# A change to a kernel

A Trainium2 kernel in Tile for eight cores. Each change is traced through the code before it is run; then its result is given, and at the end why.

## The inputs

From the reference program:

~~~python
D_MODEL = 1024
BATCH = 1
SEQ = 1024
DEPTH = 1
D_RNN = D_MODEL
RNN_HEADS = 8
RNN_BLOCK = D_RNN // RNN_HEADS
RNN_CONV = 4
RG_C = 8.0
ATT_HEADS = 8
HEAD_DIM = 128
ATT_WIDTH = ATT_HEADS * HEAD_DIM
Q_BLOCK = 128
D_FF = 3 * D_MODEL
FFN_CONV = 3
EPS = 1e-6
IN_SPLITS = (D_RNN, D_RNN, ATT_WIDTH, ATT_WIDTH, ATT_WIDTH, D_MODEL, D_MODEL)
D_IN = sum(IN_SPLITS)
kernel_name = "hybrid_rglru_stickbreak_adaln_convffn"
_drawn_inputs = setup_float32
def setup_float32(seed: int = 0) -> dict:
    key = jax.random.key(0)
    ks = jax.random.split(key, 24)
    n = jax.random.normal
    L, D = DEPTH, D_MODEL
    u = jax.random.uniform(ks[10], (L, D_RNN), minval=0.9, maxval=0.999)
    a0 = u ** (1.0 / RG_C)
    lam = jnp.log(a0) - jnp.log1p(-a0)
    return {
        "x": n(ks[0], (BATCH, SEQ, D), jnp.float32),
        "c": n(ks[1], (BATCH, D), jnp.float32),
        "ada_w": n(ks[2], (L, D, 6 * D), jnp.float32) * (0.5 * D ** -0.5),
        "ada_b": n(ks[3], (L, 6 * D), jnp.float32) * 0.01,
        "norm1_g": 1.0 + 0.05 * n(ks[4], (L, D), jnp.float32),
        "w_in": n(ks[5], (L, D, D_IN), jnp.float32) * D ** -0.5,
        "conv_w": n(ks[6], (L, RNN_CONV, D_RNN), jnp.float32) * RNN_CONV ** -0.5,
        "conv_b": n(ks[7], (L, D_RNN), jnp.float32) * 0.01,
        "rg_wa": n(ks[8], (L, RNN_HEADS, RNN_BLOCK, RNN_BLOCK), jnp.float32) * RNN_BLOCK ** -0.5,
        "rg_ba": n(ks[9], (L, D_RNN), jnp.float32) * 0.01,
        "rg_wx": n(ks[11], (L, RNN_HEADS, RNN_BLOCK, RNN_BLOCK), jnp.float32) * RNN_BLOCK ** -0.5,
        "rg_bx": n(ks[12], (L, D_RNN), jnp.float32) * 0.01,
        "rg_lambda": lam.astype(jnp.float32),
        "q_norm_g": 1.0 + 0.05 * n(ks[13], (L, HEAD_DIM), jnp.float32),
        "k_norm_g": 1.0 + 0.05 * n(ks[14], (L, HEAD_DIM), jnp.float32),
        "w_out": n(ks[15], (L, D, D), jnp.float32) * D ** -0.5,
        "norm2_g": 1.0 + 0.05 * n(ks[16], (L, D), jnp.float32),
        "ffn_up": n(ks[17], (L, D, 2 * D_FF), jnp.float32) * D ** -0.5,
        "ffn_conv_w": n(ks[18], (L, FFN_CONV, 2 * D_FF), jnp.float32) * FFN_CONV ** -0.5,
        "ffn_conv_b": n(ks[19], (L, 2 * D_FF), jnp.float32) * 0.01,
        "ffn_down": n(ks[20], (L, D_FF, D), jnp.float32) * D_FF ** -0.5,
    }
def setup_float32(seed=0):
    import zlib
    import numpy as np
    out = dict(_drawn_inputs(seed))
    spreads = {}
    factors = {'ada_b': 2.856,
     'conv_b': 5.451,
     'rg_ba': 64.0,
     'rg_bx': 25.317,
     'q_norm_g': 8.0,
     'k_norm_g': 8.0,
     'ffn_conv_b': 8.0}
    for name, (base, spread) in spreads.items():
        noise = np.random.default_rng([zlib.crc32(name.encode()), seed]).standard_normal(out[name].shape)
        drawn = base * np.exp(spread * noise) if base else spread * noise
        out[name] = __import__('jax').numpy.asarray(drawn.astype(out[name].dtype))
    for name, factor in factors.items():
        out[name] = (out[name] * factor).astype(out[name].dtype)
    return out
def setup_inputs():
    return {k: jnp.asarray(v).astype(jnp.bfloat16) for k, v in setup_float32(0).items()}
~~~

## The kernel

This version passes the check below.

~~~python
from concourse import mybir, bass
from concourse.masks import make_identity
G = [list(range(8))]
BF = mybir.dt.bfloat16
F32 = mybir.dt.float32
AF = mybir.ActivationFunctionType
ALU = mybir.AluOpType
AX = mybir.AxisListType
ET = mybir.EngineType
ALLC = ("core_a", "core_b", "hbm")
EPS = 1e-6
SYNC = mybir.DependencyInfo(mybir.DependencyClass.Sync, mybir.DependencyReason.DATA)
def input_shard_spec():
    return {
        "c": (None, ALLC),
        "ada_w": (None, ALLC, None),
        "conv_w": (None, None, ALLC),
        "conv_b": (None, ALLC),
        "rg_wa": (None, ALLC, None, None),
        "rg_ba": (None, ALLC),
        "rg_wx": (None, ALLC, None, None),
        "rg_bx": (None, ALLC),
        "rg_lambda": (None, ALLC),
    }
def kernel(tc, ins, outs):
    nc = tc.nc
    V, S, P, T, SY = nc.vector, nc.scalar, nc.gpsimd, nc.tensor, nc.sync
    def gate(load, after):
        tc.add_manual_dep(load.ins, after.ins.name, SYNC, reason="hold the load back")
    def bcast(pairs, pat, kind, stream):
        dsts = [d for d, _ in pairs]
        with tc.collective(replica_groups=G, shared_outs=dsts, sems=len(pairs), stream=stream) as cc:
            incs = [cc.remote_dma_broadcast_einops(d, s, remote_sem=cc.sems[i], **{kind: pat})
                    for i, (d, s) in enumerate(pairs)]
            for i, d in enumerate(dsts):
                cc.wait_inc(cc.sems[i], incs[i], acquire=[d])
    with tc.sbuf_pool(name="cst", bufs=1) as cst, \
         tc.sbuf_pool(name="wts", bufs=1) as wts, \
         tc.sbuf_pool(name="act", bufs=1) as act, \
         tc.sbuf_pool(name="wk", bufs=2) as wk, \
         tc.psum_pool(name="big", bufs=6) as pbig, \
         tc.psum_pool(name="tp", bufs=2) as ptp:
        def bank(nm, shape=None):
            return pbig.tile(shape or [128, 512], F32, name=nm, tag="b")
        cT = cst.tile([128, 1], BF, name="cT")
        S.dma_start(out=cT[:], in_=ins["c"][0, :].rearrange("(p f) -> p f", f=1))
        aw = wts.tile([128, 6144], BF, name="aw", tag="aw")
        SY.dma_start(out=aw[:, 0:2048], in_=ins["ada_w"][0, :, 0:2048])
        xv = ins["x"][0].rearrange("(t p) f -> p t f", p=128)
        xa = [wts.tile([128, 4, 1024], BF, name="xa%d" % i, tag="wd%d" % i) for i in range(2)]
        for t in range(4):
            SY.dma_start(out=xa[0][:, t, :], in_=xv[:, t, :])
        pid = nc.sync.partition_id()
        erows = cst.tile([64, 128], BF, name="erows")
        S.dma_start(out=erows[0:48, :], in_=ins["ada_b"][0, :].rearrange("(j p) -> j p", p=128))
        S.dma_start(out=erows[48:56, :], in_=ins["norm1_g"][0, :].rearrange("(j p) -> j p", p=128))
        S.dma_start(out=erows[56:64, :], in_=ins["norm2_g"][0, :].rearrange("(j p) -> j p", p=128))
        win = wts.tile([128, 8, 896], BF, name="win", tag="win")
        wi = ins["w_in"][0].rearrange("(k p) f -> p k f", p=128)
        def load_win(s):
            return SY.dma_start(out=win[:, :, s * 128 : (s + 1) * 128], in_=wi[:, :, bass.ds(pid * 128 + s * 1024, 128)])
        for t in range(4):
            SY.dma_start(out=xa[1][:, t, :], in_=xv[:, 4 + t, :])
        load_win(0)
        load_win(2)
        frows = cst.tile([10, 128], BF, name="frows")
        SY.dma_start(out=frows[0:4, :], in_=ins["conv_w"][0])
        for i, n in enumerate(["conv_b", "rg_ba", "rg_bx", "rg_lambda", "q_norm_g", "k_norm_g"]):
            SY.dma_start(out=frows[4 + i : 5 + i, :], in_=ins[n][:])
        rgw = wts.tile([128, 2, 128], BF, name="rgw")
        SY.dma_start(out=rgw[:, 0, :], in_=ins["rg_wa"][0, 0])
        SY.dma_start(out=rgw[:, 1, :], in_=ins["rg_wx"][0, 0])
        for n in (3, 4, 1, 5, 6):
            load_win(n)
        mhalf = cst.tile([128, 8], F32, name="mhalf")
        V.memset(mhalf[:], -0.5)
        onec = cst.tile([128, 1], BF, name="onec")
        V.memset(onec[:], 1.0)
        idf = cst.tile([128, 128], F32, name="idf")
        make_identity(nc, idf[:])
        idb = cst.tile([128, 128], BF, name="idb")
        P.tensor_copy(idb[:], idf[:])
        mneg = cst.tile([128, 128], BF, name="mneg")
        P.memset(mneg[:], 0.0)
        P.affine_select(out=mneg[:], in_=mneg[:], compare_op=ALU.is_gt, fill=1e30, base=0,
                        pattern=[[-1, 128]], channel_multiplier=1)
        ones64 = cst.tile([64, 128], F32, name="ones64")
        V.memset(ones64[:], 1.0)
        modp = cst.tile([128, 48], F32, name="modp")
        modr2 = cst.tile([128, 8, 32], F32, name="modr2")
        mods = cst.tile([128, 48], F32, name="mods")
        modr1 = cst.tile([128, 8, 16], F32, name="modr1")
        A1 = cst.tile([128, 8], F32, name="A1")
        ecol = cst.tile([128, 64], F32, name="ecol")
        pm = ptp.tile([128, 48], F32, name="pm", tag="tp")
        for j in range(16):
            T.matmul(pm[:, j : j + 1], lhsT=aw[:, j * 128 : (j + 1) * 128], rhs=cT[:], start=True, stop=True)
        V.tensor_copy(modp[:, 0:16], pm[:, 0:16])
        bcast([(modr1[:], modp[:, 0:16])], "R p f -> S p R f", "repeat", "m")
        pe_e = ptp.tile([128, 64], BF, name="pe_e", tag="tp")
        T.transpose(pe_e[:], erows[:], idb[0:64, 0:64])
        V.tensor_copy(ecol[:], pe_e[:])
        hT = [[act.tile([128, 4, 512], BF, name="hT%d%d" % (h, i), tag="hT%d%d" % (h, i)) for i in range(2)] for h in range(2)]
        ss = cst.tile([128, 8], F32, name="ss")
        rs = cst.tile([128, 8], F32, name="rs")
        pts = [[pbig.tile([128, 2, 512], BF, name="pts", tag="b") for _ in range(4)], None]
        def norm1_sq(t):
            g = slice(t, t + 1)
            xt = xa[t // 4][:, t % 4, :]
            sq = wk.tile([128, 1024], BF, name="sq", tag="aT")
            if t not in (1, 3):
                S.activation(sq[:], xt, AF.Square, accum_out=ss[:, g])
            else:
                V.scalar_tensor_tensor(sq[:], xt, 1.0, xt, op0=ALU.mult, op1=ALU.mult, accum_out=ss[:, g])
            P.tensor_scalar(rs[:, g], ss[:, g], 1.0 / 1024, EPS, op0=ALU.mult, op1=ALU.add)
            P.tensor_tensor(rs[:, g], rs[:, g], mhalf[:, 0:1], op=ALU.pow)
        def norm1_tr(t):
            h, c0 = t // 4, (t % 4) * 128
            xn = wk.tile([128, 1024], BF, name="xn", tag="at")
            V.tensor_scalar(xn[:], xa[h][:, t % 4, :], rs[:, t : t + 1], None, op0=ALU.mult)
            for k in range(8):
                T.transpose(pts[h][k // 2][:, k % 2, c0 : c0 + 128], xn[:, k * 128 : (k + 1) * 128], idb[:])
        def norm1_fold():
            V.tensor_reduce(mods[:, 0:16], modr1[:].rearrange("p r f -> p f r"), axis=AX.X, op=ALU.add)
            V.tensor_tensor(mods[:, 0:16], mods[:, 0:16], ecol[:, 0:16], op=ALU.add)
            V.scalar_tensor_tensor(A1[:], mods[:, 8:16], 1.0, ecol[:, 48:56], op0=ALU.add, op1=ALU.mult)
        def norm1_out(h):
            for k in range(8):
                o, i_ = hT[h][k // 4][:, k % 4, :], pts[h][k // 2][:, k % 2, :]
                if (k // 2) % 2 == 0:
                    V.tensor_scalar(o, i_, A1[:, k : k + 1], mods[:, k : k + 1], op0=ALU.mult, op1=ALU.add)
                else:
                    S.activation(o, i_, AF.Identity, scale=A1[:, k : k + 1], bias=mods[:, k : k + 1])
        fcol = cst.tile([128, 10], F32, name="fcol")
        cb, lam = fcol[:, 4:5], fcol[:, 7:8]
        dg = cst.tile([128, 4, 128], BF, name="dg")
        sp = cst.tile([128, 1], F32, name="sp")
        spc = cst.tile([128, 2], F32, name="spc")
        hb = cst.tile([128, 2], F32, name="hb")
        gqk = cst.tile([128, 1], F32, name="gqk")
        def small_cols():
            pf = ptp.tile([128, 10], BF, name="pf", tag="tp")
            T.transpose(pf[:], frows[:], idb[0:10, 0:10])
            V.tensor_copy(fcol[:], pf[:])
            for k in range(4):
                V.tensor_scalar(dg[:, k, :], idb[:], fcol[:, k : k + 1], None, op0=ALU.mult)
            S.activation(sp[:], lam, AF.Softplus, scale=-1.0)
            V.tensor_scalar(spc[:, 0:1], sp[:], -4.0, None, op0=ALU.mult)
            V.tensor_scalar(spc[:, 1:2], sp[:], 4.0, None, op0=ALU.mult)
            V.tensor_scalar(hb[:], fcol[:, 5:7], 0.5, None, op0=ALU.mult)
            V.scalar_tensor_tensor(gqk[:], fcol[:, 8:9], -(128.0 ** -0.5), fcol[:, 9:10], op0=ALU.mult, op1=ALU.mult)
        def projT(s, h, nm):
            ps = bank(nm)
            for k in (0, 1, 4, 5, 2, 3, 6, 7):
                T.matmul(ps[:], lhsT=win[:, k, s * 128 : (s + 1) * 128], rhs=hT[h][k // 4][:, k % 4, :],
                         start=(k == 0), stop=(k == 7))
            return ps
        xr = act.tile([128, 1028], BF, name="xr")
        V.memset(xr[:, 0:4], 0.0)
        xc = act.tile([128, 1024], BF, name="xc")
        hs = act.tile([128, 1024], BF, name="hs")
        gy = act.tile([128, 1024], BF, name="gy")
        aas, ths, tis = [None, None], [None, None], [None, None]
        dum = cst.tile([1, 2], F32, name="dum")
        def preload(func):
            S.activation(dum[:, 0:1], onec[0:1, :], func)
        def half(h):
            return slice(h * 512, h * 512 + 512)
        xps, qps = {}, {}
        def xr_mm(h):
            xps[h] = projT(0, h, "p_xr")
        def xr_copy(h):
            V.tensor_copy(xr[:, 4 + h * 512 : 516 + h * 512], xps[h][:])
        def conv(h):
            pc = bank("pc")
            for k in range(4):
                T.matmul(pc[:], lhsT=dg[:, k, :], rhs=xr[:, 1 + k + h * 512 : 513 + k + h * 512], start=(k == 0), stop=(k == 3))
            V.tensor_scalar(xc[:, half(h)], pc[:], cb, None, op0=ALU.add)
        def rgates(h):
            pr = bank("p_r")
            T.matmul(pr[:], lhsT=rgw[:, 0, :], rhs=xc[:, half(h)], start=True, stop=True)
            tr = wk.tile([128, 512], F32, name="tr", tag="tr")
            S.activation(tr[:], pr[:], AF.Tanh, scale=0.5, bias=hb[:, 0:1])
            pi = bank("p_i")
            T.matmul(pi[:], lhsT=rgw[:, 1, :], rhs=xc[:, half(h)], start=True, stop=True)
            ti = wk.tile([128, 512], F32, name="ti", tag="ti")
            aa = wk.tile([128, 512], F32, name="aa", tag="aa")
            S.activation(aa[:], tr[:], AF.Exp, scale=spc[:, 0:1], bias=spc[:, 0:1])
            th = wk.tile([128, 512], F32, name="th", tag="th")
            S.activation(th[:], tr[:], AF.Tanh, scale=spc[:, 1:2], bias=spc[:, 1:2])
            S.activation(ti[:], pi[:], AF.Tanh, scale=0.5, bias=hb[:, 1:2])
            a2 = wk.tile([128, 512], F32, name="a2", tag="a2")
            V.tensor_tensor(a2[:], aa[:], aa[:], op=ALU.mult)
            V.scalar_tensor_tensor(th[:], a2[:], 1.0, th[:], op0=ALU.add, op1=ALU.mult)
            V.scalar_tensor_tensor(ti[:], ti[:], 1.0, xc[:, half(h)], op0=ALU.add, op1=ALU.mult)
            aas[h], ths[h], tis[h] = aa, th, ti
        def rsqrt(h):
            S.activation(ths[h][:], ths[h][:], AF.Sqrt, scale=0.0625)
        def rscan_mul(h):
            V.tensor_tensor(tis[h][:], ths[h][:], tis[h][:], op=ALU.mult)
        def rscan_h(h):
            V.tensor_tensor_scan(hs[:, half(h)], aas[h][:], tis[h][:], 0.0 if h == 0 else hs[:, 511:512], op0=ALU.mult, op1=ALU.add)
        def rscan(h):
            rscan_mul(h)
            rscan_h(h)
        yps = {}
        def yr_part(h):
            ps = projT(1, h, "p_yr")
            yps[h] = ps
        def yr_act(h):
            S.activation(gy[:, half(h)], yps[h][:], AF.Gelu_apprx_tanh)
            V.tensor_tensor(gy[:, half(h)], gy[:, half(h)], hs[:, half(h)], op=ALU.mult)
        qT = act.tile([128, 1024], BF, name="qT")
        kT = act.tile([128, 1024], BF, name="kT")
        kv = act.tile([128, 8, 256], BF, name="kv")
        qms = cst.tile([128, 8], F32, name="qms")
        kss = cst.tile([128, 8], F32, name="kss")
        rk = cst.tile([128, 8], F32, name="rk")
        qsqs, ats, pys = {}, {}, {}
        tga, tgb = [None, None], [None, None]
        mxA = [act.tile([128, 8, 64], BF, name="mxA%d" % h) for h in range(2)]
        def q_mm(h):
            qps[h] = projT(2, h, "p_q")
        def q_act(h):
            qsqs[h] = wk.tile([128, 512], BF, name="qsq", tag="qsq")
            S.activation(qsqs[h][:], qps[h][:], AF.Square)
            V.tensor_copy(qT[:, half(h)], qps[h][:])
        def kv_part(h, g):
            pkv = bank("pkv", [128, 2, 256])
            for b in range(2):
                c0 = (g * 2 + b) * 128
                for k in range(8):
                    T.matmul(pkv[:, b, :], lhsT=hT[h][k // 4][:, k % 4, c0 : c0 + 128], rhs=win[:, k, 384:640],
                             start=(k == 0), stop=(k == 7))
            t0 = h * 4 + 2 * g
            V.tensor_copy(kv[:, t0 : t0 + 2, :], pkv[:])
            for b in range(2):
                k = kv[:, t0 + b, 0:128]
                ksq = wk.tile([128, 128], BF, name="ksq", tag="ksq")
                if g == 0:
                    V.scalar_tensor_tensor(ksq[:], k, 1.0, k, op0=ALU.mult, op1=ALU.mult, accum_out=kss[:, t0 + b : t0 + b + 1])
                else:
                    S.activation(ksq[:], k, AF.Square, accum_out=kss[:, t0 + b : t0 + b + 1])
        def q_norm(h):
            h4 = slice(h * 4, h * 4 + 4)
            pqs = ptp.tile([128, 4], F32, name="pqs", tag="tp")
            for i in range(4):
                T.matmul(pqs[:, i : i + 1], lhsT=qsqs[h][:, i * 128 : (i + 1) * 128], rhs=onec[:], start=True, stop=True)
            V.tensor_scalar(qms[:, h4], pqs[:], 1.0 / 128, EPS, op0=ALU.mult, op1=ALU.add)
            P.tensor_tensor(qms[:, h4], qms[:, h4], mhalf[:, 0:4], op=ALU.pow)
        def k_rms(h):
            h4 = slice(h * 4, h * 4 + 4)
            V.tensor_scalar(kss[:, h4], kss[:, h4], 1.0 / 128, EPS, op0=ALU.mult, op1=ALU.add)
            P.tensor_tensor(rk[:, h4], kss[:, h4], mhalf[:, 0:4], op=ALU.pow)
        def k_norm(h):
            kn = wk.tile([128, 4, 128], BF, name="kn", tag="kn")
            ptk = ptp.tile([128, 4, 128], BF, name="ptk", tag="tp")
            for b in range(4):
                V.tensor_scalar(kn[:, b, :], kv[:, h * 4 + b, 0:128], rk[:, h * 4 + b : h * 4 + b + 1], None, op0=ALU.mult)
                T.transpose(ptk[:, b, :], kn[:, b, :], idb[:])
            V.tensor_scalar(kT[:, half(h)].rearrange("p (b f) -> p b f", b=4), ptk[:], gqk[:], None, op0=ALU.mult)
        pzs, us, pps = {}, {}, {}
        def scores_mm(i):
            n = (i + 1) * 128
            pzs[i] = []
            for h0 in range(0, n, 512):
                h1 = min(h0 + 512, n)
                pz = bank("pz")
                T.matmul(pz[:, 0 : h1 - h0], lhsT=qT[:, i * 128 : (i + 1) * 128], rhs=kT[:, h0:h1], start=True, stop=(h1 != n))
                if h1 == n:
                    T.matmul(pz[:, i * 128 - h0 : n - h0], lhsT=idb[:], rhs=mneg[:], start=False, stop=True)
                pzs[i].append((pz, h0, h1))
        def scores_u(i):
            us[i] = wk.tile([128, 1024], F32, name="u", tag="u")
            for pz, h0, h1 in pzs[i]:
                S.activation(us[i][:, h0:h1], pz[:, 0 : h1 - h0], AF.Sigmoid, scale=qms[:, i : i + 1])
        def scores_p(i):
            n = (i + 1) * 128
            u = us[i]
            pp = wk.tile([128, 1025], F32, name="pp", tag="pp")
            V.memset(pp[:, n : n + 1], 1.0)
            V.tensor_tensor_scan(pp[:, 0:n][:, ::-1], u[:, 0:n][:, ::-1], u[:, 0:n][:, ::-1], 1.0, op0=ALU.mult, op1=ALU.bypass)
            pps[i] = pp
        def scores_d(i):
            n = (i + 1) * 128
            pp = pps[i]
            ats[i] = wk.tile([128, 1024], BF, name="at", tag="at")
            (V if i == 4 else P).tensor_tensor(ats[i][:, 0:n], pp[:, 1 : n + 1], pp[:, 0:n], op=ALU.subtract)
        def scores(i):
            scores_mm(i)
            scores_u(i)
            scores_p(i)
            scores_d(i)
        def values_tr(i):
            pat = ptp.tile([128, 8, 128], BF, name="pat", tag="tp")
            for j in range(i + 1):
                T.transpose(pat[:, j, :], ats[i][:, j * 128 : (j + 1) * 128], idb[:])
            aT = wk.tile([128, 8, 128], BF, name="aT", tag="aT")
            S.copy(aT[:, 0 : i + 1, :], pat[:, 0 : i + 1, :])
            ats[i] = aT
        def values(i):
            h = i // 4
            if i % 4 == 3:
                pys[h] = bank("py")
            c0 = (i % 4) * 128
            for j in range(i + 1):
                T.matmul(pys[h][:, c0 : c0 + 128], lhsT=kv[:, j, 128:256], rhs=ats[i][:, j, :], start=(j == 0), stop=(j == i))
        gps = {}
        def gate_mm(s, h):
            gps[s, h] = projT(s, h, "p_g")
        def gate_a_act(h):
            if (5, h) not in gps:
                gate_mm(5, h)
            tga[h] = wk.tile([128, 512], F32, name="tga", tag="tr")
            S.activation(tga[h][:], gps[5, h][:], AF.Tanh, scale=0.5)
        def gate_a(h):
            if tga[h] is None:
                gate_a_act(h)
            V.scalar_tensor_tensor(gy[:, half(h)], tga[h][:], 1.0, gy[:, half(h)], op0=ALU.add, op1=ALU.mult)
        def gate_b(h):
            if (6, h) not in gps:
                gate_mm(6, h)
            tgb[h] = wk.tile([128, 512], F32, name="tgb", tag="th")
            S.activation(tgb[h][:], gps[6, h][:], AF.Tanh, scale=0.5)
        def mix(h):
            V.scalar_tensor_tensor(tgb[h][:], tgb[h][:], 1.0, pys[h][:], op0=ALU.add, op1=ALU.mult)
            mx = wk.tile([128, 512], BF, name="mx", tag="mx")
            V.scalar_tensor_tensor(mx[:], tgb[h][:], 0.5, gy[:, half(h)], op0=ALU.mult, op1=ALU.add)
            return mx
        SY.dma_start(out=aw[:, 2048:6144], in_=ins["ada_w"][0, :, 2048:6144])
        wo = [wts.tile([128, 4, 1024], BF, name="wo%d" % i, tag="wo%d" % i) for i in range(2)]
        wov = ins["w_out"][0].rearrange("(k p) f -> p k f", p=128)
        for i in range(4):
            SY.dma_start(out=wo[i // 2][:, 2 * (i % 2) : 2 * (i % 2) + 2, :], in_=wov[:, 2 * i : 2 * i + 2, :])
        xrs = act.tile([128, 1024], BF, name="xrs", tag="xt")
        xT = act.tile([128, 8, 128], BF, name="xT")
        for hh in range(2):
            SY.dma_start(out=xrs[hh * 64 : hh * 64 + 64, :], in_=ins["x"][0, bass.ds(pid * 64 + hh * 512, 64), :])
        gr = cst.tile([3, 8, 128], BF, name="gr")
        gcol = cst.tile([128, 8, 3], F32, name="gcol")
        fcw = ins["ffn_conv_w"][0]
        for hf in range(2):
            SY.dma_start(out=gr[:, hf * 3 : hf * 3 + 3, :],
                         in_=fcw[:, bass.ds(pid * 384 + hf * 3072, 384)].rearrange("t (b p) -> b t p", p=128))
            SY.dma_start(out=gr[:, 6 + hf, :],
                         in_=ins["ffn_conv_b"][0, bass.ds(pid * 384 + hf * 3072, 384)].rearrange("(b p) -> b p", p=128))
        wup = wts.tile([128, 8, 768], BF, name="wup")
        wu = ins["ffn_up"][0].rearrange("(k p) f -> p k f", p=128)
        for hf in range(2):
            SY.dma_start(out=wup[:, :, hf * 384 : hf * 384 + 384], in_=wu[:, :, bass.ds(pid * 384 + hf * 3072, 384)])
        def small_tr():
            ptx = ptp.tile([128, 8, 128], BF, name="ptx", tag="tp")
            for k in range(8):
                T.transpose(ptx[:, k, :], xrs[:, k * 128 : (k + 1) * 128], idb[:])
            V.tensor_copy(xT[:], ptx[:])
            pg = ptp.tile([128, 8, 4], BF, name="pg", tag="tp")
            for j in range(8):
                T.transpose(pg[:, j, 0:3], gr[:, j, :], idb[0:3, 0:3])
            V.tensor_copy(gcol[:], pg[:, :, 0:3])
        x1T = act.tile([128, 8, 128], F32, name="x1T")
        x1b = act.tile([128, 8, 128], BF, name="x1b", tag="xt")
        x1k = act.tile([128, 8, 128], BF, name="x1k", tag="xT")
        hA = [act.tile([128, 8, 128], BF, name="hA%d" % b) for b in range(3)]
        A2 = cst.tile([128, 8], F32, name="A2")
        g2d = nc.dram_tensor("g2d", [8, 128], F32)
        halo = act.tile([128, 3, 2, 2], F32, name="halo")
        anchors = {}
        def mod2():
            pm2 = ptp.tile([128, 48], F32, name="pm2", tag="tp")
            for j in range(16, 48):
                T.matmul(pm2[:, j : j + 1], lhsT=aw[:, j * 128 : (j + 1) * 128], rhs=cT[:], start=True, stop=True)
            V.tensor_copy(modp[:, 16:48], pm2[:, 16:48])
            bcast([(modr2[:], modp[:, 16:48])], "R p f -> S p R f", "repeat", "m")
            V.tensor_reduce(mods[:, 16:48], modr2[:].rearrange("p r f -> p f r"), axis=AX.X, op=ALU.add)
            V.tensor_tensor(mods[:, 16:48], mods[:, 16:48], ecol[:, 16:48], op=ALU.add)
            V.scalar_tensor_tensor(A2[:], mods[:, 32:40], 1.0, ecol[:, 56:64], op0=ALU.add, op1=ALU.mult)
        def gate2_row():
            g2b = act.tile([128, 1024], F32, name="g2b", tag="hT10")
            pgt = ptp.tile([8, 128], F32, name="pgt", tag="tp")
            T.transpose(pgt[:], mods[:, 40:48], idf[:])
            g2r = cst.tile([8, 128], F32, name="g2r")
            V.tensor_copy(g2r[:], pgt[:])
            SY.dma_start(out=g2d[:, :], in_=g2r[:])
            SY.dma_start(out=g2b[:], in_=g2d[:, :].rearrange("a b -> (a b)").unsqueeze(0).broadcast_to([128, 1024]))
            return g2b
        def colb(t, j0):
            return t[:, j0 : j0 + 8].unsqueeze(2).broadcast_to([128, 8, 64])
        pmss, r2s, prbs, xas, sq2s = {}, {}, {}, {}, {}
        pos = {}
        def out_mm(h, m0=0, m1=8):
            if m0 == 0:
                pos[h] = bank("po", [128, 8, 64])
            for m in range(m0, m1):
                for k in range(8):
                    T.matmul(pos[h][:, m, :], lhsT=wo[k // 4][:, k % 4, m * 128 : (m + 1) * 128], rhs=mxA[h][:, k, :], start=(k == 0), stop=(k == 7))
        def out_res(h):
            x1 = x1T[:, :, h * 64 : h * 64 + 64]
            t1 = wk.tile([128, 8, 64], F32, name="t1", tag="aa")
            V.tensor_tensor(t1[:], pos[h][:], colb(mods, 16), op=ALU.mult)
            V.tensor_tensor(x1, t1[:], xT[:, :, h * 64 : h * 64 + 64], op=ALU.add)
            sq2s[h] = wk.tile([128, 8, 64], BF, name="sq2", tag="qsq")
            S.activation(sq2s[h][:], x1, AF.Square)
            xas[h] = wk.tile([128, 8, 64], F32, name="xa2", tag="a2")
            V.tensor_tensor(xas[h][:], x1, colb(A2, 0), op=ALU.mult)
            S.copy(x1b[:, :, h * 64 : h * 64 + 64], x1)
        def norm2_ms(h):
            pms = ptp.tile([64, 1], F32, name="pms", tag="tp")
            for m in range(8):
                T.matmul(pms[:], lhsT=sq2s[h][:, m, :], rhs=onec[:], start=(m == 0), stop=(m == 7))
            pmss[h] = pms
        def norm2_rs(h):
            r2 = cst.tile([64, 2], F32, name="r2%d" % h)
            V.tensor_scalar(r2[:, 0:1], pmss[h][:], 1.0 / 1024, EPS, op0=ALU.mult, op1=ALU.add)
            P.tensor_tensor(r2[:, 1:2], r2[:, 0:1], mhalf[0:64, 0:1], op=ALU.pow)
            r2s[h] = r2
        def norm2_bc(h):
            r2 = r2s[h]
            rep = wk.tile([64, 128], F32, name="rep", tag="rep")
            V.tensor_scalar(rep[:], ones64[:], r2[:, 1:2], None, op0=ALU.mult)
            prb = ptp.tile([128, 64], F32, name="prb", tag="tp")
            T.matmul(prb[:], lhsT=rep[:], rhs=idf[0:64, 0:64], start=True, stop=True)
            prbs[h] = prb
        def norm2_out(h):
            prb = prbs[h]
            V.tensor_tensor(xas[h][:], xas[h][:], prb[:].unsqueeze(1).broadcast_to([128, 8, 64]), op=ALU.mult)
            own2 = wk.tile([128, 8, 64], BF, name="own2", tag="mx")
            V.tensor_tensor(own2[:], xas[h][:], colb(mods, 24), op=ALU.add)
            return own2
        ups, tgs, hds = {}, {}, {}
        def up_mm(h, b, hf):
            ps = bank("p_up")
            c0 = hf * 384 + b * 128
            for k in range(8):
                mm = T.matmul(ps[:], lhsT=wup[:, k, c0 : c0 + 128], rhs=h2T[h][k // 4][:, :, k % 4, :], start=(k == 0), stop=(k == 7))
                if k == 0:
                    anchors["up%d%d%d" % (h, b, hf)] = mm
            ups[h, b, hf] = ps
        def up_conv(h, b, hf):
            ps = ups[h, b, hf]
            w = [gcol[:, hf * 3 + t, b : b + 1] for t in range(3)]
            t0 = wk.tile([128, 512], F32, name="t0", tag="ti")
            S.activation(t0[:], ps[:], AF.Identity, scale=w[2], bias=gcol[:, 6 + hf, b : b + 1])
            if h == 0:
                S.copy(halo[:, b, hf, :], ps[:, 510:512])
            V.scalar_tensor_tensor(t0[:, 1:512], ps[:, 0:511], w[1], t0[:, 1:512], op0=ALU.mult, op1=ALU.add)
            if h == 1:
                V.scalar_tensor_tensor(t0[:, 0:1], halo[:, b, hf, 1:2], w[1], t0[:, 0:1], op0=ALU.mult, op1=ALU.add)
                V.scalar_tensor_tensor(t0[:, 0:2], halo[:, b, hf, :], w[0], t0[:, 0:2], op0=ALU.mult, op1=ALU.add)
            V.scalar_tensor_tensor(t0[:, 2:512], ps[:, 0:510], w[0], t0[:, 2:512], op0=ALU.mult, op1=ALU.add)
            return t0
        def up_g(h, b):
            tgs[h, b] = up_conv(h, b, 0)
        def up_v(h, b):
            v0 = up_conv(h, b, 1)
            gg = wk.tile([128, 512], BF, name="gg", tag="gg")
            S.activation(gg[:], tgs[h, b][:], AF.Gelu_apprx_tanh)
            hds[h, b] = wk.tile([128, 512], BF, name="hd", tag="hd", bufs=3)
            V.tensor_tensor(hds[h, b][:], gg[:], v0[:], op=ALU.mult)
        def send_f(h, b):
            send_a2a(hA[b][:, :, h * 64 : h * 64 + 64], hds[h, b])
        def send(dst, src, pat, kind):
            sem = free_sems.pop()
            inc = cc.remote_dma_broadcast_einops(dst, src, remote_sem=sem, **{kind: pat})
            cc.wait_inc(sem, inc, acquire=[dst])
        def send_a2a(dst, src):
            send(dst, src[:].rearrange("p (s f) -> p s f", s=8), "R p S f -> S p R f", "rearrange")
        def send_h2(h, own2):
            for i in range(2):
                send(h2T[h][i][:], own2[:, 4 * i : 4 * i + 4, :], "R p k f -> S p R k f", "repeat")
        def x1_rows():
            ptr = ptp.tile([128, 8, 128], BF, name="ptr", tag="tp")
            for m in range(8):
                T.transpose(ptr[:, m, :], x1b[:, m, :], idb[:])
            V.tensor_copy(x1k[:], ptr[:])
        def ffn_down():
            pds = [bank("pd%d" % q) for q in range(2)]
            for b, q in ((0, 0), (1, 0), (0, 1), (2, 0), (1, 1), (2, 1)):
                for r in range(8):
                    j = 3 * r + b
                    T.matmul(pds[q][:], lhsT=hA[b][:, r, :], rhs=wd[j // 4][:, j % 4, q * 512 : q * 512 + 512],
                             start=(b == 0 and r == 0), stop=(b == 2 and r == 7))
            for q in range(2):
                o32 = wk.tile([128, 512], F32, name="o32", tag="aa")
                V.tensor_tensor(o32[:], pds[q][:], g2b[:, q * 512 : q * 512 + 512], op=ALU.mult)
                ob = wk.tile([128, 512], BF, name="ob", tag="kn")
                V.tensor_tensor(ob[:], o32[:], x1k[:, 4 * q : 4 * q + 4, :].rearrange("p a b -> p (a b)"), op=ALU.add)
                oA = wts.tile([128, 8, 512], BF, name="oA%d" % q, tag="wo%d" % q)
                bcast([(oA[:], ob[:])], "R p f -> S p R f", "repeat", "o")
                for h in range(2):
                    SY.dma_start(out=outs[0][0, h * 512 : h * 512 + 512, q * 512 : q * 512 + 512].rearrange("(r p) f -> p r f", p=64),
                                 in_=oA[h * 64 : h * 64 + 64, :, :])
        with tc.manual_schedule(engines={ET.PE, ET.Activation, ET.DVE, ET.Pool}):
            norm1_sq(0)
            norm1_sq(1)
            norm1_tr(0)
            norm1_sq(3)
            norm1_sq(2)
            norm1_tr(1)
            norm1_tr(2)
            norm1_tr(3)
            norm1_sq(4)
            norm1_sq(5)
            norm1_sq(6)
            norm1_fold()
            norm1_out(0)
            norm1_sq(7)
            xr_mm(0)
            pts[1] = [pbig.tile([128, 2, 512], BF, name="pts", tag="b") for _ in range(4)]
            norm1_tr(4)
            norm1_tr(5)
            xr_copy(0)
            norm1_tr(6)
            small_cols()
            q_mm(0)
            norm1_tr(7)
            q_act(0)
            conv(0)
            norm1_out(1)
            rgates(0)
        with tc.manual_schedule(engines={ET.PE, ET.Activation}):
            kv_part(0, 0)
            q_norm(0)
            kv_part(0, 1)
            k_rms(0)
            yr_part(0)
            rsqrt(0)
            xr_mm(1)
            xr_copy(1)
            k_norm(0)
            rscan(0)
            yr_act(0)
            preload(AF.Sigmoid)
            conv(1)
            for i in (3, 2, 1, 0):
                scores(i)
            mod2()
            gate_a(0)
            values_tr(3)
            gate_b(0)
        h2T = [[act.tile([128, 8, 4, 64], BF, name="h2T%d%d" % (h, i), tag=("h2T0%d" if h == 0 else "hT0%d") % i) for i in range(2)]
               for h in range(2)]
        land = [mxA[0], mxA[1], h2T[0][0], h2T[0][1], h2T[1][0], h2T[1][1]] + hA
        with tc.collective(replica_groups=G, shared_outs=[t[:] for t in land], sems=12, stream="w") as cc:
            free_sems = list(cc.sems)
            with tc.manual_schedule(engines={ET.PE, ET.Activation}):
                values_tr(2)
                values(3)
                values_tr(1)
                values(2)
                values_tr(0)
                values(1)
                rgates(1)
                values(0)
                send_a2a(mxA[0][:], mix(0))
                q_mm(1)
                q_act(1)
                small_tr()
                rsqrt(1)
                kv_part(1, 0)
                q_norm(1)
            wd = [wts.tile([128, 4, 1024], BF, name="wd%d" % j, tag=("wd0", "wd1", "wd2", "wd3", "aw", "win")[j]) for j in range(6)]
            wdv = ins["ffn_down"][0].rearrange("(k p) f -> p k f", p=128)
            after = ["up000", "up000", "up001", "up010", "up011", "up020", "up021", "up100", "up100", "up101", "up101", "up110"]
            def load_wd(lo, hi):
                for n in range(lo, hi):
                    j, i = n // 2, n % 2
                    gate(SY.dma_start(out=wd[j][:, 2 * i : 2 * i + 2, :], in_=wdv[:, j * 4 + 2 * i : j * 4 + 2 * i + 2, :]), anchors[after[n]])
            with tc.manual_schedule(engines={ET.PE, ET.Activation, ET.DVE, ET.Pool}):
                kv_part(1, 1)
                k_rms(1)
                preload(AF.Sigmoid)
                gate_mm(5, 1)
                rscan_mul(1)
                out_mm(0, 0, 4)
                k_norm(1)
                out_mm(0, 4, 8)
                gate_a_act(1)
                scores_mm(7)
                scores_u(7)
                out_res(0)
                scores_mm(6)
                gate_mm(6, 1)
                norm2_ms(0)
                scores_p(7)
                norm2_rs(0)
                scores_d(7)
                scores_u(6)
                rscan_h(1)
                gate_b(1)
                scores_mm(5)
                norm2_bc(0)
                scores_p(6)
                scores_u(5)
                scores_mm(4)
                own2 = norm2_out(0)
                send_h2(0, own2)
                scores_d(6)
                scores_p(5)
                scores_d(5)
                scores_u(4)
                scores_p(4)
                scores_d(4)
                values_tr(7)
                preload(AF.Gelu_apprx_tanh)
                yr_part(1)
                values(7)
                yr_act(1)
                gate_a(1)
                values_tr(6)
                values(6)
                values_tr(5)
                values_tr(4)
                values(5)
                values(4)
                mx1 = mix(1)
                send_a2a(mxA[1][:], mx1)
            with tc.manual_schedule(engines={ET.PE, ET.Activation}):
                up_mm(0, 0, 0)
                up_mm(0, 0, 1)
                up_g(0, 0)
                up_v(0, 0)
                load_wd(0, 3)
                out_mm(1)
                out_res(1)
                up_mm(0, 1, 0)
                norm2_ms(1)
                norm2_rs(1)
                up_mm(0, 1, 1)
                up_g(0, 1)
                norm2_bc(1)
                send_h2(1, norm2_out(1))
                send_f(0, 0)
                up_v(0, 1)
                send_f(0, 1)
                up_mm(0, 2, 0)
                up_mm(0, 2, 1)
                up_g(0, 2)
                up_v(0, 2)
                send_f(0, 2)
                x1_rows()
                g2b = gate2_row()
                load_wd(3, 7)
                for b in range(3):
                    up_mm(1, b, 0)
                    up_g(1, b)
                    up_mm(1, b, 1)
                    up_v(1, b)
                    send_f(1, b)
            load_wd(7, 12)
        ffn_down()
~~~

## The check

Each version is built for the chip and then run in the instruction-level simulator with its race detector on. The run must end, and the outputs must be finite and agree with the reference within bounds. A version can fail by a data race, a semaphore race, a deadlock, NaN or inf, wrong values, a read of memory that it has not written, or a refusal by the build. The simulator fills memory that was never written with NaN and refuses most reads of bytes that still belong to an earlier tile. Tile gives a tile its slot at its first write; tiles of one tag take their slots in the order in which the code first writes them, while other ready work may be reordered; a deadlock over slots is found when the kernel is built. The race detector takes semaphore waits and drains, with what follows from them, as order. Queue order serves between TensorE's matmuls and transposes, except in the row-tile case below; on another engine it does not order a compute instruction's write after an earlier compute instruction's read, whatever the distance. It also counts as data races, when nothing orders them, two engines on one PSUM bank and 32-partition quadrant, reads included; two matmuls from different row tiles of one tiling mode into one bank and quadrant; and two Pool instructions in which different Q7 cores both read or both write the same 16 partitions, the cores being counted from each operand's start partition. A wait on an engine's compute instruction covers its earlier compute instructions. Most reads of SBUF or PSUM bytes last written under another tensor's name are refused, padding included.

## Change 1, to the kernel above

~~~diff
--- before.py
+++ after.py
@@ -1,5 +1,7 @@
 from concourse import mybir, bass
+from concourse.libnrt import CoreAddress, get_dma_mask_from_physical
 from concourse.masks import make_identity
+from concourse.replica_groups import logical_to_physical_core_id
 G = [list(range(8))]
 BF = mybir.dt.bfloat16
 F32 = mybir.dt.float32
@@ -474,6 +476,7 @@
             V.tensor_copy(x1k[:], ptr[:])
         def ffn_down():
             pds = [bank("pd%d" % q) for q in range(2)]
+            obs, oAs = [], []
             for b, q in ((0, 0), (1, 0), (0, 1), (2, 0), (1, 1), (2, 1)):
                 for r in range(8):
                     j = 3 * r + b
@@ -484,11 +487,24 @@
                 V.tensor_tensor(o32[:], pds[q][:], g2b[:, q * 512 : q * 512 + 512], op=ALU.mult)
                 ob = wk.tile([128, 512], BF, name="ob", tag="kn")
                 V.tensor_tensor(ob[:], o32[:], x1k[:, 4 * q : 4 * q + 4, :].rearrange("p a b -> p (a b)"), op=ALU.add)
-                oA = wts.tile([128, 8, 512], BF, name="oA%d" % q, tag="wo%d" % q)
-                bcast([(oA[:], ob[:])], "R p f -> S p R f", "repeat", "o")
-                for h in range(2):
-                    SY.dma_start(out=outs[0][0, h * 512 : h * 512 + 512, q * 512 : q * 512 + 512].rearrange("(r p) f -> p r f", p=64),
-                                 in_=oA[h * 64 : h * 64 + 64, :, :])
+                obs.append(ob)
+                oAs.append(wts.tile([128, 8, 512], BF, name="oA%d" % q, tag="wo%d" % q))
+            with tc.collective(replica_groups=G, shared_outs=[t[:] for t in oAs], sems=2, stream="o") as cc:
+                for arm in tc.SwitchCoreId([ET.Pool, ET.SP], n=128):
+                    rank = arm.logical % 8
+                    first = arm.logical - rank
+                    phys = logical_to_physical_core_id(first)
+                    to = CoreAddress.from_physical(phys)
+                    for q in range(2):
+                        cc.remote_dma(oAs[q][:, rank, :], obs[q][:], remote_sem=cc.sems[q], pid=to.pnc, routing_id=to.rid,
+                                      dma_engine_mask=get_dma_mask_from_physical(arm.pa.phys, phys))
+                    if rank == 0:
+                        total = sum(get_dma_mask_from_physical(logical_to_physical_core_id(first + r), phys).bit_count() for r in range(8))
+                        for q in range(2):
+                            cc.wait_inc(cc.sems[q], total, acquire=[oAs[q][:]])
+                            for h in range(2):
+                                SY.dma_start(out=outs[0][0, h * 512 : h * 512 + 512, q * 512 : q * 512 + 512].rearrange("(r p) f -> p r f", p=64),
+                                             in_=oAs[q][h * 64 : h * 64 + 64, :, :])
         with tc.manual_schedule(engines={ET.PE, ET.Activation, ET.DVE, ET.Pool}):
             norm1_sq(0)
             norm1_sq(1)
~~~

### Trace

1. The hunks in order:
- Imports: `CoreAddress`, `get_dma_mask_from_physical`, `logical_to_physical_core_id`. No memory is touched.
- `obs, oAs = [], []` in `ffn_down`: Python lists.
- In the `q` loop, the per-`q` `bcast` and the two output DMAs go. `ob` (tag "kn") and `oA` (tags "wo0", "wo1") are kept in lists.
- New: one collective on stream "o" with `sems=2` over both `oA` tiles. Inside it, `tc.SwitchCoreId([ET.Pool, ET.SP], n=128)` has one arm per logical core. Each arm sends `obs[q]` to column `rank` of `oAs[q]` on the group's first core. Only the arm with `rank == 0` waits and stores to `outs[0]`.

2. Slots for `ob`. Tag "kn" is in `wk`, `bufs=2`. Earlier users are the `kn` tiles of `k_norm(0)` and `k_norm(1)`, last read by the transposes into `ptk`, long before `ffn_down`. Trip q=0 takes one slot, q=1 the other. Both now live until the sends, so two live tiles sit in two slots. No third "kn" tile follows. Does q=1's `ob` wait for a send that itself waits for q=1? Only a single-slot tag would do that, and `bufs=2` rules it out.

3. Slots for `o32`: tag "aa", `bufs=2`, earlier used by `aa` and `t1`. Each `o32` is read by the add into `ob` on the same trip. `t1` of `out_res(1)` is read by the next DVE line. The lifetime is unchanged by the change.

4. Slots for `oA`. Each is [128, 8, 512] BF, 8 KiB a partition, the same as `wo0`/`wo1` at [128, 4, 1024] BF, so no growth. The weights are last read by `out_mm(1)`, and each `oA` has its own tag in a `bufs=1` pool. Before, the two were claimed by two collectives in turn; now by one. Neither claim depends on the other, since the tags differ. Could a peer's write land while core 0 still reads `wo`? `shared_outs=[t[:] for t in oAs]` lists both tiles with the collective, the same form in which the "w" collective offers `land`, into which peers write tiles reusing "hT00" and "hT01". The implementation of the ready signal is not printed. In data terms, too, each sender's `ob` needs `hA[b]` pieces from core 0's `send_f(1, 2)`. That does not by itself prove that core 0's `out_mm(1)` has finished, but core 0's up-projections for h=1 need `send_h2(1, ...)`, which descends from `out_res(1)`, which reads `pos[1]` written by `out_mm(1)`. So data causality also puts core 0's last `wo` read before any peer's complete `ob`.

5. Shapes. `oAs[q][:, rank, :]` is [128, 512] BF, steps inside one partition row; `obs[q][:]` is [128, 512] BF. For rank 0 the columns are 0..511 of the row, for rank 3 they are 1536..2047, for rank 7 they are 3584..4095, the end of the 4096-element row. The eight pieces are disjoint and cover the tile, 8 × 1024 bytes = 8192 bytes.

6. Row order. Token rows of core r come from `bass.ds(pid * 64 + hh * 512, 64)` at partitions `hh * 64`. The store reads `oAs[q][h * 64 : h * 64 + 64, :, :]` into rows `h * 512 + r * 64 + p`. With column r filled by rank r this matches. Is `arm.logical % 8` the same number as the `R` of the old pattern? `G` is `list(range(8))`, so for a base that is a multiple of 8, rank equals group position. For logical 0..7, `first` is 0; for logical 13, rank 5 and first 8. All eight senders of a group compute the same `phys`.

7. Semaphore counts. Every sender's `remote_dma` for q carries `dma_engine_mask=get_dma_mask_from_physical(arm.pa.phys, phys)`. The receiver sums `.bit_count()` of that function over `logical_to_physical_core_id(first + r)` for r = 0..7, so its own send is included. The suspicion is that a plain DMA raises its semaphore by 16, not by mask bits. The Trainium skill's DMA page says each participating engine posts a +1 and that the remainder is written by the issuing sequencer for HWDGE. For a remote DMA with a mask the skill does not say what is posted. The printed lines take the mask width as the count, while the rest of the kernel uses the returned increment. If each masked engine posts one, the sum is exact; eight sends of w bits give 8w. The printed lines hold nothing that contradicts this, though they do not prove it.

8. Premature wait. Eight sends share `cc.sems[q]`. The skill's DMA page warns that two DMAs sharing a semaphore can satisfy an intermediate value early. Here only the full total of all eight is awaited, and q=0 and q=1 have separate semaphores. No subset reaches the total, so no stale column is admitted.

9. Reads after arrival. `cc.wait_inc(cc.sems[q], total, acquire=[oAs[q][:]])` comes before the two SP stores of the same q, in the same arm, with Pool and SP both named in the switch. Tile gives the cross-engine wait from the acquire to the store. The `obs` reads by the sends follow DVE writes through the same tracking; both `ob` tiles are finished before any arm needs them. Nothing overwrites `obs` afterwards.

10. Does any core hang? Ranks 1 to 7 send and have no `cc.wait_inc` in the arm. Rank 0's wait needs sends from seven peers, whose `ob` tiles depend on the earlier "w" exchange, now complete, and not on rank 0's wait. There is no cycle. On ranks 1 to 7 the semaphores receive no increments from the eight sends, which all go to the first core, and no `cc.wait_inc` stands in those arms. Removed waits: each core's acquire of its own `oA`; on ranks 1 to 7 no instruction reads `oA`, so no unwritten bytes are read there.

11. Outputs. Before, every core stored the full result in its own `outs[0]`; now only the first core of the group does. Is an unwritten output on cores 1 to 7 read by the check? The printed lines have no output shard declaration, and how outputs are collected is not shown. Stores to the first core cover all rows: h in 0..1, r in 0..7, p in 0..63, q in 0..1, 1024 × 1024. If a later core's copy were compared, its contents would be unwritten and count as NaN.

12. Operand legality: remote DMA runs SBUF to SBUF, no PSUM, dtype BF both sides, 128 partitions. No X-bar transpose is in the kernel, so the hang the skill ties to transposes beside remote writes has no party here.

13. Weighing. No certain fault follows from the printed lines. Slots, shapes, row mapping, full-total waiting and data causality all close. The riskiest new access is the store from `oAs[q]` on rank 0, closed by `cc.wait_inc(cc.sems[q], total, acquire=[oAs[q][:]])`. The residual risks are the outputs left unwritten on seven cores, the increment per mask bit, and the builder's view of an acquire present in only some arms. The forecast is that it will pass.

Verdict before the run: it passes the check (chance of passing: 69 in 100).

### Result

The version passed the check.

## Why change 1 passed

A near version read memory that it had not written, or went out of bounds:

~~~text
concourse.bass_interp.WorkerFailure: Worker process crashed during simulation: 2 (exit code 1), 3 (exit code 1), 4 (exit code 1), 5 (exit code 1), 6 (exit code 1), 7 (exit code 1)
Worker 2 raised RuntimeError: Attempt to read data for sbuf tensor oA0_1473 (id: 192) accessed memory that's potentially conflicting with
- wo0_232 (line 333, id: 51)
(The other workers' errors are in this exception's `raised`, and on stderr.)
~~~

From that version to this one:

~~~diff
--- before.py
+++ after.py
@@ -491,5 +491,5 @@
                 oAs.append(wts.tile([128, 8, 512], BF, name="oA%d" % q, tag="wo%d" % q))
             with tc.collective(replica_groups=G, shared_outs=[t[:] for t in oAs], sems=2, stream="o") as cc:
-                for arm in tc.SwitchCoreId([ET.Pool], n=128):
+                for arm in tc.SwitchCoreId([ET.Pool, ET.SP], n=128):
                     rank = arm.logical % 8
                     first = arm.logical - rank
@@ -503,8 +503,7 @@
                         for q in range(2):
                             cc.wait_inc(cc.sems[q], total, acquire=[oAs[q][:]])
-            for q in range(2):
-                for h in range(2):
-                    SY.dma_start(out=outs[0][0, h * 512 : h * 512 + 512, q * 512 : q * 512 + 512].rearrange("(r p) f -> p r f", p=64),
-                                 in_=oAs[q][h * 64 : h * 64 + 64, :, :])
+                            for h in range(2):
+                                SY.dma_start(out=outs[0][0, h * 512 : h * 512 + 512, q * 512 : q * 512 + 512].rearrange("(r p) f -> p r f", p=64),
+                                             in_=oAs[q][h * 64 : h * 64 + 64, :, :])
         with tc.manual_schedule(engines={ET.PE, ET.Activation, ET.DVE, ET.Pool}):
             norm1_sq(0)
~~~

The easiest place to break is who reads `oAs`. After this change only the first core of the group receives the eight columns, so on ranks 1 to 7 `oAs[q]` is never filled. The line that keeps this right is `if rank == 0:`, with the `SY.dma_start` stores (two for each q) now under it, together with `ET.SP` in `tc.SwitchCoreId([ET.Pool, ET.SP], n=128)`, which takes the store's queue into the arms.

The near version left those stores after the arms, so every core ran them. Its message names `oA0_1473` conflicting with `wo0_232`, and workers 2 to 7 crashed: worker 2 read bytes last written as `wo0`, under the shared tag "wo0"; the errors of workers 3 to 7 are not printed, but those cores ran the same stores. Worker 1 is not in the list, and the message does not say why.

On rank 0 the stores read only after the count: `cc.wait_inc(cc.sems[q], total, acquire=[oAs[q][:]])` itself holds no engine, but this core's later reads of `oAs[q]` wait for `total`. That total sums the same `get_dma_mask_from_physical` over all eight senders, each column `rank` being one sender's.

On a chip. No chip run of this version is shown, and a pass in the simulator leaves that open.

The trace in hindsight. The forecast was right. Steps 9 and 10 decided it: the stores follow the acquire in one arm, and on ranks 1 to 7 "no instruction reads `oA`", which is exactly what the near version broke.

Step 4's data chain holds: h=1 up-projections descend from `pos[1]`, after `out_mm(1)`.

Step 7 rested on a guess that each masked engine posts one; the run ended without hang or race, so the sum agrees in the simulator. Step 11 left open how outputs are collected; the pass shows that the stores on the first core satisfy the check. Step 13's doubt over an acquire in only some arms is settled too: such arms are allowed.

To carry over. When a broadcast becomes a gather to one core, check that every read of the gathered tile sits in that core's arm, with the reading engine named in the switch, and that the awaited total sums all senders.
